# A change to a kernel

A Trainium2 kernel in raw Bass. Each change is traced through the code before it is run; then its result is given, and at the end why.

## The inputs

From the reference program:

~~~python
D_MODEL = 1024
BATCH = 1
SEQ = 1024
DEPTH = 1
N_MIXERS = 2
N_SB_LAYERS = (DEPTH + N_MIXERS - 1) // N_MIXERS
N_NSA_LAYERS = DEPTH // N_MIXERS
N_HEADS = 16
HEAD_DIM = 64
MIX_WIDTH = N_HEADS * HEAD_DIM
N_KV_HEADS = 4
GROUP = N_HEADS // N_KV_HEADS
SB_IN = 3 * MIX_WIDTH
NSA_IN = MIX_WIDTH + 6 * N_KV_HEADS * HEAD_DIM + 3 * N_HEADS
D_FF = ((8 * D_MODEL + 2) // 3 + 255) // 256 * 256
PLE_DIM = 256
Q_BLOCK = 128
REL_BUCKETS = 32
REL_MAX_DIST = 128
CMP_LEN = 32
CMP_STRIDE = 16
CMP_HIDDEN = 256
SEL_LEN = 64
SEL_TOPK = 16
WINDOW = 512
FORCED_SCORE = 100.0
EPS = 1e-6
_first_inputs = first_inputs
_narrow_inputs = first_inputs
EXPAND = 2
D_INNER = EXPAND * D_MODEL
D_CONV = D_INNER // 2
D_RET = D_INNER - D_CONV
RET_HEADS = 4
RET_QK_DIM = 256
RET_V_DIM = D_RET // RET_HEADS
CONV_WIDTH = 31
CHUNK = 128
ROPE_BASE = 10000.0
NORM_EPS = 1e-6
N_IN = 3 * D_CONV + 2 * RET_HEADS * RET_QK_DIM + 2 * D_RET
_first_inputs_2 = second_inputs
CHUNK_3 = 64
def setup_inputs(seed=0):
    out = dict(first_inputs(seed))
    for name, value in second_inputs(seed + 1).items():
        if name != "x":
            out[name + "_2"] = value
    for name, value in third_inputs(seed + 2).items():
        if name != "x":
            out[name + "_3"] = value
    return out
def setup_inputs(seed=0):
    import zlib
    import numpy as np
    out = dict(_drawn_inputs(seed))
    spreads = {}
    factors = {'conv_b_3': 2.71, 'ple_norm_w_3': 4.004}
    for name, (base, spread) in spreads.items():
        noise = np.random.default_rng([zlib.crc32(name.encode()), seed]).standard_normal(out[name].shape)
        drawn = base * np.exp(spread * noise) if base else spread * noise
        out[name] = __import__('jax').numpy.asarray(drawn.astype(out[name].dtype))
    for name, factor in factors.items():
        out[name] = (out[name] * factor).astype(out[name].dtype)
    return out
~~~

## The kernel

This version passes the check below. Parts that the changes do not touch are left out, as marked.

~~~python
from contextlib import ExitStack
import numpy as np
import concourse.bass as bass
from concourse import mybir
P = 128
D = 1024
KT = D // P
T = 1024
HALF = T // 2
F32 = mybir.dt.float32
F32R = mybir.dt.float32r
ACT = mybir.ActivationFunctionType
# ... lines 13 to 21 left out
RET_HEADS, RET_DIM = 4, 256
CHUNKS = T // P
# ... lines 24 to 61 left out
def pair_unit(m, th, paired=True):
# ... lines 63 to 97 left out
RET_ORDER = [("v", 0)] + [x for hd in range(RET_HEADS) for x in
                          [("qk", hd)] + ([("v", hd + 1)] if hd + 1 < RET_HEADS else []) + [("out", hd)]]
# ... lines 100 to 110 left out
RET_SPAN = 256
RET_SPANS = T // RET_SPAN
# ... lines 113 to 157 left out
MATS = ["ident", "after", "upto", "ones", "span_end"]
# ... lines 159 to 171 left out
def squares_added(name, k):
# ... lines 173 to 198 left out
def build(nc, ins, out, last=None):
# ... lines 200 to 203 left out
    ctx = ExitStack()
    with ctx:
        sems = {}
        def S(name):
            if name not in sems:
                sems[name] = ctx.enter_context(nc.semaphore(name))
            return sems[name]
        def sb(name, shape, dt=F32, stack=ctx):
            return stack.enter_context(nc.sbuf_tensor(name, shape, dt))
        def dram(name, shape):
            return nc.dram_tensor(name, shape, F32, kind="Internal").ap()
        banks = [ctx.enter_context(nc.psum_tensor(f"bank{b}", [P, 512], F32)) for b in range(2)]
        with ExitStack() as st:
# ... lines 217 to 220 left out
        mod = sb("mod", [P, 24])
        modg = sb("modg", [P, KT])
        eps = sb("eps", [P, 1])
        with ExitStack() as st:
            own_key = sb("own_key", [P, T], mybir.dt.bfloat16, st)
        dt = sb("dt", [P, CHUNKS, SSD_HEADS])
        da = sb("da", [P, CHUNKS, SSD_HEADS])
        msum = sb("msum", [P, 2 * P])
        with ExitStack() as st:
# ... lines 230 to 235 stand in the diff
        s5c = sb("s5c", [P, 12, S5_PAIRS])
        s5p = sb("s5p", [P, 2, S5_TAU + 1, S5_PAIRS])
        sb("pad_small", [P, 8])
        h = sb("h", [P, KT, T])
        xh = sb("xh", [P, KT, T], F32R)
        xl = sb("xl", [P, KT, T], F32R)
        raw = sb("raw", [P, 2, KT, P])
        wh = sb("wh", [P, 2, KT, P], F32R)
        wl = sb("wl", [P, 2, KT, P], F32R)
        M = {name: mats[:, i, :] for i, name in enumerate(MATS)}
# ... lines 246 to 250 left out
        with ExitStack() as st:
# ... lines 252 to 255 left out
        with ExitStack() as st:
# ... lines 257 to 259 left out
            vtok = sb("vtok", [P, 2, CHUNKS, 2 * P], F32, st)
# ... lines 261 to 264 left out
        with ExitStack() as st:
# ... lines 266 to 270 left out
        with ExitStack() as st:
            pad_mod = sb("pad_mod", [P, 20 * T], F32, st)
            rawm = sb("rawm", [P, KT, 2 * P], F32, st)
        with ExitStack() as st:
# ... lines 275 to 281 left out
        with ExitStack() as st:
# ... lines 283 to 289 left out
        with ExitStack() as st:
            pad_8 = sb("pad_glu", [P, 4 * T], F32, st)
            sv = sb("sv", [P, 2, 2, T], F32, st)
        with ExitStack() as st:
            tabs = sb("tabs", [P, 4, T], F32, st)
            qr = sb("qr", [P, 2, T], F32, st)
            kr = sb("kr", [P, 2, T], F32, st)
            vt = sb("vt", [P, CHUNKS, 2 * P], F32, st)
            ot = sb("ot", [P, 2, T], F32, st)
# ... lines 299 to 304 left out
        with ExitStack() as st:
# ... lines 306 to 311 left out
        with ExitStack() as st:
# ... lines 313 to 325 left out
            dec = sb("dec", [P, 3, CHUNKS, SSD_HEADS], F32, st)
        s5 = h[:, :, :].rearrange("p k t -> p (k t)").rearrange("p (c q b) -> p c q b", c=2, q=S5_PAIRS)
        with ExitStack() as st:
# ... lines 329 to 343 left out
        with ExitStack() as st:
# ... lines 345 to 348 left out
        with ExitStack() as st:
# ... lines 350 to 384 left out
        def ret_unit(kind, hd):
            return units("ret") + RET_UNIT[kind, hd]
# ... lines 387 to 392 left out
        def evicted(eng, unit):
            eng.wait_ge(S(f"bank_free{unit.b % 2}"), unit.half(1))
# ... lines 395 to 513 left out
        def _(pe):
# ... lines 515 to 627 left out
            def norm_sum_wide(name, k):
                last_added = ADDED_TILES[name] - 1
                if k == last_added:
                    pe.wait_ge(S("norm_added"), squares_added(name, k))
# ... lines 632 to 636 left out
                    mm = nc.tensor.matmul(banks[NORM_BANK.get(name, 2) + th][:, :], M["ones"],
                                          x[:, th * HALF:(th + 1) * HALF], start=k == last_added, stop=k == KT - 1)
                    if th or k == KT - 1:
                        mm.then_inc(S("norm_summed"), 1)
            def norm_sum(name, k):
# ... lines 642 to 648 left out
                ones = M["ones"][:, 0:1]
                if k == last_added > 0:
                    pe.wait_ge(S("norm_added"), squares_added(name, k))
# ... lines 652 to 688 left out
                    mm = nc.tensor.matmul(banks[6][:, m:m + 1], msum[:, m * P:(m + 1) * P], M["ones"][:, 0:1],
                                          start=m == 0, stop=True, skip_group_check=True)
# ... lines 691 to 727 left out
            def scores(g, c):
# ... lines 729 to 732 left out
                for th in range(2):
                    evicted(pe, units("attn") + (last_unit - 1 + th))
                for a in range(2):
# ... lines 736 to 738 left out
                    rows = slice(a * HEAD_DIM, (a + 1) * HEAD_DIM)
# ... lines 740 to 742 left out
            def turn_weights(g, c):
                if c not in parts(g):
                    return
                for a in range(2):
# ... lines 747 to 750 left out
                    for q in range(part_width(g, c) // P):
                        s = c * HALF + q * P
                        mm = nc.tensor.transpose(banks[6 + n % 2][:, q * P:(q + 1) * P], ab[:, g % 2, a, s:s + P],
                                                 M["ident"])
                    mm.then_inc(S("at_full"), 1)
            def values(g):
# ... lines 757 to 759 left out
                if i == 0:
                    for u in range(4):
                        evicted(pe, a_unit(("v", j // 2, u)))
                pe.wait_ge(S("at_ready"), parts_before(g + 1))
                t = slice(i % 4 * P, (i % 4 + 1) * P)
                for s in range(i + 1):
                    keys = slice(0, P - 1 if s == i else P)
                    for a in range(2):
                        rows = slice(a * HEAD_DIM, (a + 1) * HEAD_DIM)
# ... lines 769 to 852 left out
                        tile_x(units("conv", i) + 2 * m, panels("conv", i) + m)
                pe.wait_ge(S("h_kept"), 2 * KT)
            def ret_v(hd, half):
                unit, panel = ret_unit("v", hd), ret_panel("v", hd)
                for u in (2 * half, 2 * half + 1):
                    v_unit(unit + u, panel, u)
# ... lines 859 to 866 stand in the diff
                def span(c):
                    return slice(c * RET_SPAN, (c + 1) * RET_SPAN)
                def scores(c):
                    if c == 2:
                        pe.wait_ge(S("rope_done"), n * 8 + 8)
                    o = banks[4 + c % 2]
                    for j in range(2):
                        for k in range(2):
                            mm = nc.tensor.matmul(o[:, 256 * j:256 * j + RET_SPAN - j * P],
                                                  kr[:, k, (2 * c + j) * P:(2 * c + j + 1) * P],
                                                  qr[:, k, c * RET_SPAN + j * P:(c + 1) * RET_SPAN],
                                                  start=k == 0, stop=k == 1, skip_group_check=True)
                    mm.then_inc(S("ret_scores"), 1)
                def turn_keys(c):
                    for j in range(2):
                        for k in range(2):
                            mm = nc.tensor.transpose(banks[3][:, (2 * j + k) * P:(2 * j + k + 1) * P],
                                                     kr[:, k, (2 * c + j) * P:(2 * c + j + 1) * P], M["ident"])
# ... lines 885 to 890 stand in the diff
                    for j in range(2):
                        for m in range(2):
                            mm = nc.tensor.matmul(o[:, m * RET_SPAN + j * P:(m + 1) * RET_SPAN],
                                                  vt[:, 2 * c + j, m * P:(m + 1) * P],
                                                  pt[:, c % 2, 256 * j:256 * j + RET_SPAN - j * P],
                                                  start=j == 0 and m == 0, stop=c == 0 and j == 1,
# ... lines 897 to 899 left out
                def earlier_values(c):
                    pe.wait_ge(S("keys_state_kept"), kept(c - 1, 2))
                    for m in range(2):
                        for k in range(2):
                            mm = nc.tensor.matmul(banks[6 + c % 2][:, m * RET_SPAN:(m + 1) * RET_SPAN],
                                                  ret_state[:, k * RET_DIM + m * P:k * RET_DIM + (m + 1) * P],
                                                  qr[:, k, span(c)], start=False, stop=k == 1, skip_group_check=True)
                    mm.then_inc(S("ret_values"), 1)
                def state(c):
                    pe.wait_ge(S("keys_state_kept"), kept(c, 1))
                    for j in range(2):
                        for k in range(2):
                            mm = nc.tensor.matmul(banks[2][:, k * RET_DIM:(k + 1) * RET_DIM],
                                                  ktok[:, (2 * j + k) * P:(2 * j + k + 1) * P], vt[:, 2 * c + j, :],
                                                  start=c == 0 and j == 0 and k == 0, stop=c == RET_SPANS - 2 and j == 1,
# ... lines 915 to 919 left out
                for c in range(RET_SPANS):
                    values(c)
                    if c:
                        earlier_values(c)
                    if c + 1 < RET_SPANS:
                        state(c)
# ... lines 926 to 937 stand in the diff
                    pe.wait_ge(S("mean_acc"), KT)
# ... lines 939 to 950 stand in the diff
                out_two(ret_unit("out", n), ret_panel("out", n), rh, rl,
                        "conv_ln" if n == RET_HEADS - 1 else None,
                        second=lambda: pe.wait_ge(S("rl_ready"), n * 2 + 2), sums_at=KT - 1)
            if "ret" in run:
                for half in range(2):
                    ret_v(0, half)
                for n in range(RET_HEADS):
                    retention(n)
            def hidden_and_out(name, high, low, sem, norm, in_high=xh, in_low=xl, split=None):
                for kind, i in TURN_ORDER:
# ... lines 961 to 967 left out
                    else:
                        pe.wait_ge(S(sem), i * 4 + 4)
                        s = slice(2 * (i % 2), 2 * (i % 2) + 2)
# ... lines 971 to 976 left out
            if "s5_u" in run:
# ... lines 978 to 988 left out
                for th in range(2):
                    bank_free(units("dt") + th)
                    t = slice(th * HALF, (th + 1) * HALF)
# ... lines 992 to 998 left out
                def dt_turn():
                    for th in range(2):
                        evicted(pe, units("dt") + th)
                    for c in range(CHUNKS):
                        mm = nc.tensor.transpose(banks[2][:, c * SSD_HEADS:(c + 1) * SSD_HEADS],
                                                 dt_rows[:, c * P:(c + 1) * P], M["ident"][0:SSD_HEADS, 0:SSD_HEADS])
                    mm.then_inc(S("dt_step"), 1)
                def dec_sum():
                    pe.wait_ge(S("da_ready"), 1)
                    for r, name in enumerate(("upto", "after", "ones")):
                        mm = nc.tensor.matmul(banks[3][:, r * P:(r + 1) * P], M[name],
# ... lines 1010 to 1023 left out
            def ssd_turn_x(c):
                pe.wait_ge(S(f"f_in{c % 2}"), (c // 2 + 1) * 16)
                for q in range(8):
                    mm = nc.tensor.transpose(banks[q // 4][:, q % 4 * P:(q % 4 + 1) * P], f[:, c % 2, q, :], M["ident"])
                mm.then_inc(S("x_turned"), 1)
            def ssd_turn_b(c):
                if c:
                    pe.wait_ge(S("state_ready"), c + 1)
                for q in range(SSD_GROUPS):
                    mm = nc.tensor.transpose(banks[6][:, q * P:(q + 1) * P], f[:, c % 2, 8 + q, :], M["ident"])
# ... lines 1034 to 1039 left out
            def ssd_decays(c):
                pe.wait_ge(S("mt_ready"), c + 1)
                for q in range(4):
# ... lines 1043 to 1046 left out
                    nc.tensor.matmul(banks[seg_banks[q]][:, :], M["after"],
# ... lines 1048 to 1057 left out
            def ssd_intra(c):
                pe.wait_ge(S("w_masked"), c + 1)
                for hd in range(SSD_HEADS):
                    mm = nc.tensor.matmul(banks[2 + hd // 8][:, hd % 8 * SSD_P:(hd % 8 + 1) * SSD_P], lt[:, hd, :],
                                          xd[:, hd * SSD_P:(hd + 1) * SSD_P], start=False, stop=True,
# ... lines 1063 to 1082 left out
            def ssd_turn_y(c):
                pe.wait_ge(S("ys_ready"), c + 1)
                for q in range(8):
                    mm = nc.tensor.transpose(banks[2 + q // 4][:, q % 4 * P:(q % 4 + 1) * P],
                                             ys[:, q * P:(q + 1) * P], M["ident"])
# ... lines 1088 to 1092 left out
                    mm = nc.tensor.matmul(banks[7][:, :], M["ones"],
                                          sq2[:, :].rearrange("p (g m t) -> p g m t", g=SSD_GROUPS, m=2)[:, :, m, :],
                                          start=m == 0, stop=m == 1)
# ... lines 1096 to 1104 left out
            if "ssd_out" in run:
# ... lines 1106 to 1128 left out
                pe.wait_ge(S("ssd_low"), CHUNKS // 2)
# ... lines 1130 to 1132 left out
                pe.wait_ge(S("ssd_low"), CHUNKS)
# ... lines 1134 to 1145 left out
        def _(act):
# ... lines 1147 to 1151 left out
            def side_high(n):
                act.wait_ge(S("side_in"), 16 * n)
                A(ph[:, :, :], pf[:, :, :], ACT.Copy).then_inc(S("ph_ready"), 1)
            def norm_square(name, k, src=h, tile=None):
                tile = k if tile is None else tile
                if k == 0 and name in ADDED_TILES:
                    act.wait_ge(S("norm_low"), SPLIT0[name])
                    A(acc[:, :], src[:, tile, :], ACT.Square).then_inc(S("norm_square"), 1)
                    return
                added = ADDED_TILES.get(name, 0)
                if k >= 2 and 1 <= k - 2 < added:
                    act.wait_ge(S("norm_added"), squares_added(name, k - 2))
                elif k >= 2:
                    act.wait_ge(S("norm_summed"), SUMMED0[name] + max(k - 1 - max(added - 1, 0), 0))
                A(nb["sq"][:, k % 2, :], src[:, tile, :], ACT.Square).then_inc(S("norm_square"), 1)
# ... lines 1167 to 1201 left out
            def attn_take(key):
# ... lines 1203 to 1212 left out
                else:
# ... lines 1214 to 1216 left out
                    A(vtok[:, i % 2, 2 * u:2 * u + 2, :], banks[u % 2][:, :].rearrange("p (c n) -> p c n", n=2 * P),
                      ACT.Copy).then_inc(S(f"bank_free{u % 2}"), 1)
# ... lines 1219 to 1245 left out
            def take_turned(g, c):
# ... lines 1247 to 1251 left out
                for a in range(2):
                    n = parts_before(g, c) + a
                    act.wait_ge(S("at_full"), n + 1)
                    A(at_[:, a, c * HALF:c * HALF + w], banks[6 + n % 2][:, :w], ACT.Copy).then_inc(S("at_ready"), 1)
# ... lines 1256 to 1268 left out
            for g in range(STEPS):
# ... lines 1270 to 1278 left out
                if g % 4 == 3:
# ... lines 1280 to 1283 left out
                    A(oh[:, j % 2, half * HALF:(half + 1) * HALF], banks[5][:, :], ACT.Copy
                      ).then_inc(S("oh_ready"), 1)
            if "ffn_first" in run:
                for k in range(KT):
                    for th in range(2):
                        evicted(act, a_unit(("half", 7, 2 * k + th)))
# ... lines 1290 to 1296 left out
                def hidden(unit, gh_before, parity, first=False):
                    for m in range(2):
# ... lines 1299 to 1302 left out
                        for th in range(2):
                            evicted(act, unit + (4 * m + pair_unit(1, th, paired)))
                            A(gh[:, parity, m, th * HALF:(th + 1) * HALF], gt[:, th, :], ACT.Copy
# ... lines 1306 to 1322 left out
            def side_take(name, norm):
                for m in range(2 * KT):
                    th = m % 2
                    produced(act, units(name) + m)
                    A(side[:, m // 2, th * HALF:(th + 1) * HALF], banks[th][:, :], ACT.Copy
# ... lines 1328 to 1346 left out
            if "side1" in run:
                for k in range(KT):
                    for th in range(2):
                        evicted(act, units("ffn_last") + (2 * k + th))
# ... lines 1351 to 1359 left out
            def conv_take(n, j, th):
# ... lines 1361 to 1364 left out
                A(sv[:, n % 2, j, th * HALF:(th + 1) * HALF], banks[u.b % 2][:, :], (ACT.Sigmoid, ACT.Copy)[j]
                  ).then_inc(S(f"bank_free{u.b % 2}"), 1)
            def convolution(n):
# ... lines 1368 to 1377 left out
                for m in range(2):
# ... lines 1379 to 1382 left out
                    for th in range(2):
                        evicted(act, unit + (4 + 2 * m + th))
                    act.dma_start(gate_spill[m, n], gates[:, m, :]).then_inc(S("gates_stored"), 16)
            if "conv" in run:
                norm_highs("first_final", "mod", {PAIR_TAKEN[j]: lambda j=j: conv_take(0, j, 0) for j in range(2)})
# ... lines 1388 to 1390 left out
            def ret_v(hd, half, unit=None):
                for u in (2 * half, 2 * half + 1) if unit is None else (2 * half + unit,):
                    produced(act, ret_unit("v", hd) + u)
                    A(vt[:, 2 * u:2 * u + 2, :], banks[u % 2][:, :].rearrange("p (c n) -> p c n", n=2 * P), ACT.Copy
# ... lines 1395 to 1398 left out
            def retention(n):
# ... lines 1400 to 1403 left out
                if n == RET_HEADS - 1:
                    conv_store(KT - 1)
                def kept(c, part):
                    return 2 * (n * (RET_SPANS - 1) + c) + part
                def keep_keys(c):
                    act.wait_ge(S("keys_and_state"), kept(c, 1))
                    A(ktok, banks[3][:, :], ACT.Copy).then_inc(S("keys_state_kept"), 1)
                def keep_state(c):
                    act.wait_ge(S("keys_and_state"), kept(c, 2))
                    A(ret_state, banks[2][:, :], ACT.Copy).then_inc(S("keys_state_kept"), 1)
# ... lines 1414 to 1421 stand in the diff
                        keep_keys(c + 1)
# ... lines 1423 to 1437 stand in the diff
                if n == 0:
                    act.wait_ge(S("conv_stored0"), KT // 2 * 16)
                    act.wait_ge(S("conv_stored1"), (KT // 2 - 1) * 16)
                if n == RET_HEADS - 1:
                    cv_load(CONV_LOADS[2])
                for th in range(2):
                    t = slice(th * HALF, (th + 1) * HALF)
                    for m in range(2):
                        act.wait_ge(S("ry_done"), n * 4 + (2 * th + m + 1))
                        A(rh[:, m, t], ot[:, m, t], ACT.Copy).then_inc(S("rh_ready"), 1)
                    if n + 1 < RET_HEADS:
                        ret_v(n + 1, 1, th)
                if n + 1 < RET_HEADS:
# ... lines 1451 to 1458 left out
            if "ret" in run:
# ... lines 1460 to 1462 left out
                for n in range(RET_HEADS):
                    retention(n)
            if "pw" in run:
# ... lines 1466 to 1469 left out
                def pw_high(i, u):
                    m, th = pair_tile(u, i == 0)
                    evicted(act, turn_unit("pw", "in", i) + u)
                    A(yh[:, 2 * (i % 2) + m, th * HALF:(th + 1) * HALF], yt[:, u % 2, :], ACT.Copy
# ... lines 1474 to 1479 left out
                for i in range(1, 4):
                    for u in (2, 3):
                        evicted(act, turn_unit("pw", "in", i - 1) + u)
# ... lines 1483 to 1488 left out
                for k in range(KT):
                    for th in range(2):
                        evicted(act, last + (2 * k + th))
# ... lines 1492 to 1502 left out
            def spill_tiles(name, first, func, permuted=False, paired=False):
                for i in turns(act, 4):
# ... lines 1505 to 1510 left out
                    for m in range(2):
# ... lines 1512 to 1517 left out
                        for th in range(2):
                            evicted(act, unit + pair_unit(m, th, together))
                        act.dma_start(spills[n * 2 + (first + m)], spill[:, m, :]).then_inc(S(f"spilled{m}"), 16)
            def ssd_steps(c, part):
# ... lines 1522 to 1524 left out
                for hd in range(8 * part, 8 * part + 8):
                    mm = A(mt[:, hd, :], M["upto"], ACT.Copy, scale=da[:, c, hd:hd + 1])
                if part:
                    mm.then_inc(S("mt_ready"), 1)
            if "s5_u" in run:
                norm_highs("second_final", taken={
                    PAIR_TAKEN[m]: lambda m=m: spill_tile(units("s5_u"), m, 0, m, ACT.Copy, True) for m in range(2)})
                spill_tiles("s5_u", 0, ACT.Copy, True, True)
                act.wait_ge(S("h_kept"), 4 * KT)
                act.dma_start(h_spill[:, :, :], h[:, :, :]).then_inc(S("h_moved"), 16)
                def s5_kernel(n):
# ... lines 1536 to 1538 left out
                    for par in range(2):
                        mm = A(gm[:, :, :].rearrange("p (q a) h -> p a q h", a=2)[:, par],
                               banks[6 + par][:, 0:4 * S5_H].rearrange("p (q h) -> p q h", h=S5_H), ACT.Copy)
# ... lines 1542 to 1550 left out
                    for c in range(2):
                        mm = A(w1[:, n % 2, c], banks[2 + c][:, :].rearrange("p (q n) -> p q n", n=P), ACT.Copy)
                    mm.then_inc(S("w1_ready"), 1)
                def s5_inputs(n):
# ... lines 1555 to 1557 left out
                    for c in range(2):
                        mm = A(s5[:, c, 4 * n:4 * n + 4, :], banks[4 + c][:, :].rearrange("p (q b) -> p q b", b=P),
                               ACT.Copy)
# ... lines 1561 to 1574 left out
                def first_tap(e):
                    if e == 0:
                        act.wait_ge(S("zeroed"), 3)
                    for th in range(2):
                        evicted(act, xbc_unit(e) + th)
# ... lines 1580 to 1582 left out
                def take_xbc(e):
                    if e >= 2:
                        act.wait_ge(S("xo_ready"), e - 1)
                    for th in range(2):
                        produced(act, xbc_unit(e) + th)
                        A(xc[:, e % 2, SSD_TAPS - 1 + th * HALF:SSD_TAPS - 1 + (th + 1) * HALF], banks[th][:, :],
                          ACT.Copy).then_inc(S(f"bank_free{th}"), 1)
# ... lines 1590 to 1664 left out
            def ssd_take_b(c):
# ... lines 1666 to 1668 left out
                A(bt[:, :], banks[6][:, :], ACT.Copy).then_inc(S("bt_ready"), 1)
            def ssd_square(c):
# ... lines 1671 to 1673 left out
                A(sq2[:, :], gz[:, :], ACT.Square).then_inc(S("ssd_square"), 1)
# ... lines 1675 to 1704 left out
            if "glu" in run:
                act.wait_ge(S("ssd_low"), CHUNKS)
# ... lines 1707 to 1713 left out
                for k in range(KT):
# ... lines 1715 to 1723 left out
                    A(y5h[:, k, :], yg[:, k % 2, :], ACT.Copy).then_inc(S("yg_high"), 1)
# ... lines 1725 to 1762 left out
        def _(dve):
            V = nc.vector
            steps_done = 0
            def link(ins):
                nonlocal steps_done
                steps_done += 1
                ins.then_inc(S("vector_step"), 1)
                dve.wait_ge(S("vector_step"), steps_done)
            def norm_add(name, k):
# ... lines 1772 to 1774 left out
                if k:
                    dve.wait_ge(S("norm_added"), squares_added(name, k - 1))
# ... lines 1777 to 1839 left out
            def add_tiles(unit, gates=None, half_way=None, norm=None, then=None):
                for n in range(KT):
                    if n == KT // 2 and half_way is not None:
                        half_way()
                    for th in range(2):
                        t = slice(th * HALF, (th + 1) * HALF)
                        produced(dve, unit + (2 * n + th))
                        if gates is None:
                            V.tensor_tensor(h[:, n, t], banks[th][:, :], h[:, n, t], ALU.add
                                            ).then_inc(S(f"bank_free{th}"), 1)
                        else:
                            V.scalar_tensor_tensor(h[:, n, t], banks[th][:, :], gates(n), h[:, n, t],
                                                   ALU.mult, ALU.add).then_inc(S(f"bank_free{th}"), 1)
                    if norm is not None and n:
                        norm_add(norm, n - 1)
                    if then is not None:
                        then(n)
# ... lines 1857 to 1960 left out
            if "ffn_first" in run:
# ... lines 1962 to 1986 left out
                def mod_products(n):
                    dve.wait_ge(S("mod_in"), n * 16 + 16)
                    for k in range(KT):
# ... lines 1990 to 1992 left out
                        else:
                            dve.wait_ge(S("mod_step"), n * 9 + k)
                            mm = V.scalar_tensor_tensor(msum[:, :], rawm[:, k, :], c_, msum[:, :], ALU.mult, ALU.add)
                        mm.then_inc(S("mod_step"), 1)
                def mod_add(n):
                    dve.wait_ge(S("mod_done"), n + 1)
                    c = COLS["ada_b_2"][0]
                    if isinstance(n, int):
                        m_, b_ = mod[:, 2 * n:2 * n + 2], cols[:, c + 2 * n:c + 2 * n + 2]
                    else:
                        m_, b_ = mod[:, bass.ds(n * 2, 2)], cols[:, bass.ds(n * 2 + c, 2)]
                    V.tensor_tensor(m_, banks[6][:, 0:2], b_, ALU.add).then_inc(S("mod_step"), 1)
# ... lines 2005 to 2009 left out
                with dve.Fori(0, TURNS["ffn"]) as i:
# ... lines 2011 to 2014 left out
                    add_tiles(unit + 8)
# ... lines 2016 to 2019 left out
                    add_tiles(unit + 32, then=lambda n: hidden_low(i * 8 + 8, 0, 1, [n // 2 - 1]) if n in (2, 4) else None)
                add_tiles(units("ffn_last"), norm="ple")
            def gate_add(name, g, norm):
                for m in range(2 * KT):
                    t = slice(m % 2 * HALF, (m % 2 + 1) * HALF)
                    evicted(dve, units(name) + m)
# ... lines 2026 to 2028 left out
                    V.tensor_tensor(h[:, m // 2, t], h[:, m // 2, t], sg[:, m % 2, :], ALU.add
# ... lines 2030 to 2040 left out
            if "conv" in run:
                dve.wait_ge(S("mod_step"), 9 * MOD_BATCHES)
                V.scalar_tensor_tensor(modg[:, :], mod[:, 8:16], 1.0, col("norm_g_2", 0, 8), ALU.add, ALU.mult
# ... lines 2044 to 2048 left out
                norm_split("first_final", lambda k: gg[:, k:k + 1], "mod")
# ... lines 2050 to 2053 left out
            def conv_input(n):
# ... lines 2055 to 2057 left out
                for th in range(2):
                    for j in range(2):
                        evicted(dve, unit + pair_unit(j, th, n == 0))
                    o, t = CONV_TAPS - 1 + th * HALF, slice(th * HALF, (th + 1) * HALF)
# ... lines 2062 to 2065 left out
            def conv_tap(n, k, acc, out):
                for th in range(2):
                    t = slice(th * HALF, (th + 1) * HALF)
                    o, a_in = acc(th), apad[:, n % 2, k + th * HALF:k + (th + 1) * HALF]
                    w = col("conv_w_2", n * CONV_TAPS + k)
                    if k == 0:
# ... lines 2072 to 2074 left out
                        V.tensor_scalar(o, a_in, w, col("conv_b_2", n), ALU.mult, ALU.add).then_inc(S("conv_step"), 1)
                        continue
                    dve.wait_ge(S("conv_step"), n * CONV_STEPS + (2 * k - 1 + th))
                    if k < CONV_TAPS - 1:
                        V.scalar_tensor_tensor(o, a_in, w, o, ALU.mult, ALU.add).then_inc(S("conv_step"), 1)
                    else:
                        if 2 <= n < KT - 1:
                            dve.wait_ge(S(f"conv_stored{n % 2}"), n // 2 * 16)
                        V.scalar_tensor_tensor(out(th), a_in, w, o, ALU.mult, ALU.add).then_inc(S("conv_done"), 1)
# ... lines 2084 to 2091 left out
            def conv_added(n, tile):
# ... lines 2093 to 2095 left out
                if n == 1:
                    V.tensor_tensor(conv_sum[:, :], cout[:, 0, :], tile, ALU.add).then_inc(S("mean_acc"), 2)
                    return
                dve.wait_ge(S("mean_acc"), n)
                V.tensor_tensor(conv_sum[:, :], conv_sum[:, :], tile, ALU.add).then_inc(S("mean_acc"), 1)
# ... lines 2101 to 2108 left out
            def ln_center(k):
                tile = LN_TILES[k]
                dve.wait_ge(S(f"pair_in{tile // 2}"), 32)
                for th in range(2):
                    dve.wait_ge(S("mean_sum"), th + 1)
                    c_ = cv[:, tile, th * HALF:(th + 1) * HALF]
                    V.scalar_tensor_tensor(c_, banks[MEAN_BANK + th][:, :], -1.0 / D, c_, ALU.mult, ALU.add
                                           ).then_inc(S("ln_centered"), 1)
            def ln_step(n):
                if LN_FIRST + n < KT:
                    ln_center(LN_FIRST + n)
                if n == 0:
# ... lines 2121 to 2126 stand in the diff
                    u0 = ret_unit("qk", n) + 4 * x
                    cos, sin = tabs[:, 2 * x, :], tabs[:, 2 * x + 1, :]
                    for th in range(2):
                        t = slice(th * HALF, (th + 1) * HALF)
                        produced(dve, u0 + th)
                        V.tensor_tensor(dst[:, 0, t], cos[:, t], banks[th][:, :], ALU.mult)
                        V.tensor_tensor(dst[:, 1, t], sin[:, t], banks[th][:, :], ALU.mult
                                        ).then_inc(S(f"bank_free{th}"), 1)
                    last_taps(2)
                    for th in range(2):
                        t = slice(th * HALF, (th + 1) * HALF)
# ... lines 2138 to 2141 left out
                            dve.wait_ge(S("gates_stored"), 2 * KT * 16)
                        V.tensor_tensor(rt[:, 0, :], sin[:, t], banks[th][:, :], ALU.mult)
                        V.tensor_tensor(rt[:, 1, :], cos[:, t], banks[th][:, :], ALU.mult
                                        ).then_inc(S(f"bank_free{th}"), 1)
                        evicted(dve, u0 + (2 + th))
                        V.tensor_tensor(dst[:, 0, t], dst[:, 0, t], rt[:, 0, :], ALU.subtract
# ... lines 2148 to 2153 stand in the diff
                    dve.wait_ge(S("ret_scores"), n * RET_SPANS + c + 1)
                    if c >= 2:
                        dve.wait_ge(S("ret_values"), n * RET_SPANS + c - 1)
                    V.tensor_tensor(pt[:, c % 2, 0:3 * P], banks[4 + c % 2][:, 0:3 * P], span_mask, ALU.mult
# ... lines 2158 to 2170 stand in the diff
                dve.wait_ge(S("rg_in"), n * 16 + 16)
                for th in range(2):
                    dve.wait_ge(S("r_spread"), n * 4 + 2 * th + 2)
                    t = slice(th * HALF, (th + 1) * HALF)
                    for m in range(2):
                        V.scalar_tensor_tensor(ot[:, m, t], ot[:, m, t], col("ret_gn_g_2", 2 * n + m), banks[2 + th][:, :],
                                               ALU.mult, ALU.mult).then_inc(S("r_scaled"), 1)
                    for m in range(2):
                        dve.wait_ge(S("r_scaled"), n * 4 + (2 * th + m + 1))
                        V.scalar_tensor_tensor(ot[:, m, t], ot[:, m, t], col("ret_gn_b_2", 2 * n + m), rg[:, m, t],
                                               ALU.add, ALU.mult).then_inc(S("ry_done"), 1)
                for th in range(2):
                    t = slice(th * HALF, (th + 1) * HALF)
                    for m in range(2):
# ... lines 2185 to 2191 stand in the diff
            if "pw" in run:
                dve.wait_ge(S("ln_centered"), 2 * KT)
                def pw_gate(i, u):
                    m, th = pair_tile(u, i == 0)
                    unit = turn_unit("pw", "in", i) + u
                    dve.wait_ge(S("cg_in"), i * 16 + 16)
                    produced(dve, unit)
# ... lines 2199 to 2202 left out
                def pw_low(i, u):
                    m, th = pair_tile(u, i == 0)
                    t, y = slice(th * HALF, (th + 1) * HALF), 2 * (i % 2) + m
# ... lines 2206 to 2213 left out
                for kind, i in TURN_ORDER:
                    if kind == "out":
                        add_tiles(turn_unit("pw", "out", i), lambda n: mod[:, 16 + n:17 + n],
                                  norm="second_final" if i == 3 else None,
                                  then=lambda n: pw_last_low(i + 1) if n == 0 and i < 3 else None)
# ... lines 2219 to 2232 left out
            if "s5_u" in run:
# ... lines 2234 to 2241 left out
                def powers(n, first):
                    r = []
                    for c in range(2):
                        q = s5p[:, c, first:first + S5_TAU, 4 * n:4 * n + 4]
                        q = q if first else q[:, ::-1]
                        r.append(q.rearrange("p a q -> p q a").unsqueeze(3).broadcast_to([P, 4, S5_TAU, S5_H]))
                    return r
                def over_tau(t):
                    return [x.unsqueeze(2).broadcast_to([P, 4, S5_TAU, S5_H]) for x in t]
                def s5_kernel(n):
                    if n:
                        dve.wait_ge(S("gm_done"), n)
                    q = [s5c[:, c, 4 * n:4 * n + 4].unsqueeze(2).broadcast_to([P, 4, S5_H]) for c in range(2)]
# ... lines 2255 to 2258 left out
                def s5_local(n):
                    dve.wait_ge(S("s5_local"), n + 1)
                    for q in range(8):
                        d_ = col("s5_D_3", 8 * n + q)
                        mm = V.scalar_tensor_tensor(u5[:, 8 * n + q, :], u5[:, 8 * n + q, :], d_,
                                                    banks[6 + q // 4][:, q % 4 * P:(q % 4 + 1) * P], ALU.mult, ALU.add)
# ... lines 2265 to 2272 left out
                def s5_add(n):
                    dve.wait_ge(S("s5_carried"), n + 1)
                    for par in range(2):
                        y = u5[:, 8 * n + par:8 * n + 8:2, 1:]
                        mm = TT(y, y, banks[4 + par][:, :].rearrange("p (g b) -> p g b", b=P)[:, :, 1:], ALU.add)
# ... lines 2278 to 2280 left out
                def advance(new, old, a, shape, last=False):
# ... lines 2282 to 2286 left out
                    link(TT(new, new, t1, ALU.add))
                    link(TT(new[:, 0], new[:, 0], t2[:, 1], ALU.subtract))
                    mm = TT(new[:, 1], new[:, 1], t2[:, 0], ALU.add)
# ... lines 2290 to 2293 left out
                def within_run(j):
                    shape = [P, 2, S5_PAIRS, S5_RUNS]
                    a = [powers_a[:, c, :, 0:1].unsqueeze(1).broadcast_to(shape) for c in range(2)]
                    advance(runs[:, :, :, :, j], runs[:, :, :, :, j - 1], a, shape)
                def next_run(g):
                    shape = [P, 2, S5_PAIRS, S5_RUN]
                    a = [powers_a[:, c].unsqueeze(1).broadcast_to(shape) for c in range(2)]
                    advance(runs[:, :, :, g, :], runs[:, :, :, g - 1, S5_RUN - 1:S5_RUN].broadcast_to(shape), a, shape,
# ... lines 2302 to 2304 left out
                while m < S5_RUN:
                    last_ = [s5q[:, c, :, m - 1:m].broadcast_to([P, S5_PAIRS, m]) for c in range(2)]
# ... lines 2307 to 2312 left out
                def xbc_taps(e):
                    m = e % 2
                    dve.wait_ge(S("x_first"), e + 1)
                    for k in range(1, SSD_TAPS):
# ... lines 2317 to 2320 left out
                        V.scalar_tensor_tensor(o, a_in, w, o, ALU.mult, ALU.add).then_inc(
                            S("x_step" if k < SSD_TAPS - 1 else "xo_ready"), 1)
                def step_widths():
                    dve.wait_ge(S("dt_step"), 6)
                    V.scalar_tensor_tensor(dt[:, :, :], dt[:, :, :], 0.0, dtmp[:, :, :], ALU.max, ALU.add
                                           ).then_inc(S("dt_step"), 1)
                    dve.wait_ge(S("dt_step"), 7)
                    V.scalar_tensor_tensor(da[:, :, :], dt[:, :, :], -1.0,
                                           expA[:, :].unsqueeze(1).broadcast_to([P, CHUNKS, SSD_HEADS]), ALU.mult,
# ... lines 2330 to 2463 left out
            if "glu" in run:
                dve.wait_ge(S("h_moved"), 32)
                for k in range(KT):
                    for u in (2 * k, 2 * k + 1):
# ... lines 2468 to 2470 left out
                        TT(h[:, m, t], banks[u % 2][:, :], h[:, m, t], ALU.add).then_inc(S(f"bank_free{u % 2}"), 1)
# ... lines 2472 to 2480 left out
                for kind, i in TURN_ORDER:
                    unit = turn_unit("glu", kind, i)
                    if kind == "out":
                        add_tiles(unit, half_way=(lambda: side_low(2)) if i == 3 else None,
                                  norm="ple3" if i == 3 else None,
                                  then=lambda n: glu_low(i + 1, 1) if n == 0 and i < 3 else None)
# ... lines 2487 to 2546 left out
    for kind, hd in RET_ORDER:
# ... lines 2548 to 2603 left out
    for hd in range(RET_HEADS):
# ... lines 2605 to 2624 left out
~~~

## The check

Each version is built for the chip and then run in the instruction-level simulator with its race detector on. The run must end, and the outputs must be finite and agree with the reference within bounds. A version can fail by a data race, a semaphore race, a deadlock, NaN or inf, wrong values, a read of memory that it has not written, or a refusal by the build. The simulator fills memory that was never written with NaN and refuses most reads of bytes that still belong to an earlier tile.

## Change 1, to the kernel above

~~~diff
--- before.py
+++ after.py
@@ -230,6 +230,7 @@
             rv = sb("rv", [P, 6, CHUNKS], F32, st)
             gs = sb("gs", [P, 2, 2, KT], F32, st)
             gg = sb("gg", [P, KT], F32, st)
+            vm = sb("vm", [P, CHUNKS], F32, st)
         dtmp = sb("dtmp", [P, CHUNKS, SSD_HEADS])
         expA = sb("expA", [P, SSD_HEADS])
         cf = sb("cf", [P, KT, 2])
@@ -859,8 +860,6 @@
             def retention(n):
                 for m in range(4):
                     tile_x(ret_unit("qk", n) + 2 * m, ret_panel("qk", n) + m)
-                evicted(pe, ret_unit("v", n) + 2)
-                evicted(pe, ret_unit("v", n) + 3)
                 pe.wait_ge(S("rope_done"), n * 8 + 6)
                 def kept(c, part):
                     return 2 * (n * (RET_SPANS - 1) + c) + part
@@ -885,6 +884,7 @@
                     mm.then_inc(S("keys_and_state"), 1)
                 def values(c):
                     pe.wait_ge(S("p_masked"), n * RET_SPANS + c + 1)
+                    pe.wait_ge(S("v_centered"), n * RET_SPANS + c + 1)
                     if c >= 2:
                         pe.wait_ge(S("o_ready"), n * RET_SPANS + c - 1)
                     o = banks[6 + c % 2]
@@ -926,12 +926,6 @@
                     if c + 2 < RET_SPANS:
                         turn_keys(c + 1)
                         scores(c + 2)
-                pe.wait_ge(S("o_ready"), n * 4 + 4)
-                for th in range(2):
-                    for m in range(2):
-                        mm = nc.tensor.matmul(banks[2 + th][:, :], M["ones"], ot[:, m, th * HALF:(th + 1) * HALF],
-                                              start=m == 0, stop=m == 1)
-                    mm.then_inc(S("ret_sum"), 1)
                 if n + 1 < RET_HEADS:
                     ret_v(n + 1, 0)
                 else:
@@ -939,12 +933,10 @@
                     for th in range(2):
                         nc.tensor.matmul(banks[MEAN_BANK + th][:, :], M["ones"], conv_sum[:, th * HALF:(th + 1) * HALF],
                                          start=True, stop=True).then_inc(S("mean_sum"), 1)
-                pe.wait_ge(S("o_square"), n * 2 + 2)
                 for th in range(2):
-                    for m in range(2):
-                        mm = nc.tensor.matmul(banks[2 + th][:, :], M["ones"], qr[:, m, th * HALF:(th + 1) * HALF],
-                                              start=m == 0, stop=m == 1)
-                    mm.then_inc(S("ret_sum"), 1)
+                    pe.wait_ge(S("squares_added"), n * 2 + th + 1)
+                    nc.tensor.matmul(banks[2 + th][:, :], M["ones"], qr[:, 0, th * HALF:(th + 1) * HALF],
+                                     start=True, stop=True).then_inc(S("ret_sum"), 1)
                 if n + 1 < RET_HEADS:
                     ret_v(n + 1, 1)
                 pe.wait_ge(S("rl_ready"), n * 2 + 1)
@@ -1414,8 +1406,9 @@
                 keep_keys(0)
                 for c in range(RET_SPANS):
                     act.wait_ge(S("ret_values"), n * RET_SPANS + c + 1)
-                    A(ot[:, :, c * RET_SPAN:(c + 1) * RET_SPAN],
-                      banks[6 + c % 2][:, :].rearrange("p (m t) -> p m t", m=2), ACT.Copy).then_inc(S("o_ready"), 1)
+                    t, o = slice(c * RET_SPAN, (c + 1) * RET_SPAN), banks[6 + c % 2][:, :].rearrange("p (m t) -> p m t", m=2)
+                    A(ot[:, :, t], o, ACT.Copy)
+                    A(qr[:, :, t], o, ACT.Square).then_inc(S("o_ready"), 1)
                     if c + 1 < RET_SPANS:
                         keep_state(c)
                     if c + 2 < RET_SPANS:
@@ -1423,15 +1416,12 @@
                 if n == RET_HEADS - 1:
                     for k in CONV_LOADS[:2]:
                         cv_load(k)
-                act.wait_ge(S("o_centered"), n * 4 + 4)
-                for m in range(2):
-                    A(qr[:, m, :], ot[:, m, :], ACT.Square).then_inc(S("o_square"), 1)
                 if n + 1 < RET_HEADS:
                     ret_v(n + 1, 0)
                 load_functions(EXP_AND_LN)
                 for th in range(2):
                     b = banks[2 + th][:, :]
-                    act.wait_ge(S("ret_sum"), n * 4 + th + 3)
+                    act.wait_ge(S("ret_sum"), n * 2 + th + 1)
                     A(b, b, ACT.Ln, bias=eps[:, 0:1], scale=1.0 / RET_DIM).then_inc(S("r_spread"), 1)
                     act.wait_ge(S("r_spread"), n * 4 + 2 * th + 1)
                     A(b, b, ACT.Exp, scale=-0.5).then_inc(S("r_spread"), 1)
@@ -2121,6 +2111,12 @@
                     norm_add("conv_ln", 0)
                 if n + 1 < KT:
                     norm_add("conv_ln", n + 1)
+            def center_values(hd, u):
+                evicted(dve, ret_unit("v", hd) + u)
+                v, mean = vt[:, 2 * u:2 * u + 2, :], vm[:, 2 * u:2 * u + 2]
+                link(V.tensor_reduce(mean, v, mybir.AxisListType.X, ALU.add))
+                V.scalar_tensor_tensor(v, mean.unsqueeze(2).broadcast_to([P, 2, RET_DIM]), -1.0 / RET_DIM, v, ALU.mult,
+                                       ALU.add).then_inc(S("v_centered"), 1)
             def retention(n):
                 dve.wait_ge(S("tabs_in"), n * 16 + 16)
                 for x, dst in enumerate((qr, kr)):
@@ -2148,6 +2144,9 @@
                                         ).then_inc(S("rope_done"), 1)
                         V.tensor_tensor(dst[:, 1, t], dst[:, 1, t], rt[:, 1, :], ALU.add
                                         ).then_inc(S("rope_done"), 1)
+                    if n == 0:
+                        for u in (2 * x, 2 * x + 1):
+                            center_values(0, u)
                     if x == 0:
                         last_taps(2)
                 for c in range(RET_SPANS):
@@ -2158,13 +2157,10 @@
                                     ).then_inc(S("p_masked"), 1)
                     if c + 1 < RET_SPANS:
                         last_taps(TAPS_IN_SPAN)
-                dve.wait_ge(S("o_ready"), n * 4 + 4)
                 for th in range(2):
-                    dve.wait_ge(S("ret_sum"), n * 4 + (th + 1))
-                    for m in range(2):
-                        o = ot[:, m, th * HALF:(th + 1) * HALF]
-                        V.scalar_tensor_tensor(o, banks[2 + th][:, :], -1.0 / RET_DIM, o, ALU.mult, ALU.add
-                                               ).then_inc(S("o_centered"), 1)
+                    t = slice(th * HALF, (th + 1) * HALF)
+                    dve.wait_ge(S("o_ready"), n * RET_SPANS + 2 * th + 2)
+                    V.tensor_tensor(qr[:, 0, t], qr[:, 0, t], qr[:, 1, t], ALU.add).then_inc(S("squares_added"), 1)
                 if n == RET_HEADS - 1:
                     for k in range(LN_FIRST):
                         ln_center(k)
@@ -2185,7 +2181,9 @@
                         dve.wait_ge(S("rh_ready"), n * 4 + (2 * th + m + 1))
                         mm = V.tensor_tensor(rl[:, m, t], ot[:, m, t], rh[:, m, t].bitcast(F32), ALU.subtract)
                     mm.then_inc(S("rl_ready"), 1)
-                add_tiles(ret_unit("out", n), lambda n: mod[:, 16 + n:17 + n], then=ln_step if n == RET_HEADS - 1 else None)
+                add_tiles(ret_unit("out", n), lambda n: mod[:, 16 + n:17 + n],
+                          then=ln_step if n == RET_HEADS - 1 else
+                          lambda k: center_values(n + 1, k // 2) if k % 2 else None)
             if "ret" in run:
                 for n in range(RET_HEADS):
                     retention(n)
~~~

### Trace

1. The hunks in order.
 - `vm` [P, 8] F32 joins the scoped small stack with `rv`, `gs`, `gg`.
 - PE `retention`: two `evicted` waits on v units 2 and 3 are dropped.
 - PE `values(c)`: a wait on `v_centered` is added.
 - PE: the `o_ready` n*4+4 wait and the sums of `ot` into banks 2 and 3 are dropped.
 - PE: the square sums use `qr[:, 0]` only, behind `squares_added`, with one `ret_sum` per half.
 - ACT span loop: a Square from banks 6/7 into `qr` is added and carries `o_ready`. The later Squares and the `o_centered` wait go. `ret_sum` becomes n*2+th+1.
 - DVE: `center_values` is new (`vt`, `vm`, `vector_step`, `v_centered`). It is called in the rope loop for head 0 and from `add_tiles` for later heads.
 - DVE: the centring of `ot` is replaced by adding the two `qr` planes.

2. Is the algebra sound? Each span output is a linear sum of `vt` rows, directly through `pt` or through `ret_state`. Subtracting each token's mean over its 256 values makes the output's mean over 256 features zero. `values` and `state` both read the centred `vt`, so no path keeps the old mean. The variance is then the sum of raw squares times `1.0 / RET_DIM`, as the Ln uses it. The result is equal up to rounding.

3. Shapes of `center_values`: `v` is [P, 2, 256] and `mean` is [P, 2]. The reduction along X gives one sum per token and chunk. The broadcast with a zero step gives [P, 2, 256]; times -1/256 plus `v` is the centred value. Both inputs are F32 in SBUF at partition 0, so the two-input quadrant hazard named by the Trainium skill's VectorE page does not arise. The update is elementwise in place. Same-engine read after write of `vm` goes through `link`, which waits on `vector_step`; that page names such a semaphore among the things that remove the stale read. The builder's parameter order for `tensor_reduce` is not printed.

4. `vm` storage: `rv` 48, `gs` 32 and `gg` 8 floats put `vm` at floats 88 to 95 of the scope. Later allocations such as `dtmp` can reuse those bytes. `dtmp` feeds `step_widths` in the ssd part, after retention. The last `vm` read is in head 2's `add_tiles`, and DVE goes on through head 3 before that part. Each `mean` slice is written by the reduction before it is read, under the name `vm`. Growth is 32 bytes inside a released scope.

5. Is `vt` written before centring? For head 0, `evicted(dve, ret_unit("v", 0) + u)` waits for the ACT copy of the unit. `RET_ORDER` puts v0 before qk0, so these evictions precede the qk units DVE takes. For n+1, `then` at k = 1, 3, 5, 7 calls u = 0, 1, 2, 3. Head n+1's v units precede out n. ACT copies their second half after each half's `rh` copies, which need `ry_done`, which DVE has already issued; each copy also waits in `produced` for PE's unit. No cycle closes here.

6. `v_centered` counts: head 0 gives 1 to 4 and head 1 gives 5 to 8. PE waits at n*4+c+1: 1 for the first, 7 for head 1 span 2, 16 for the last. Span c reads `vt[:, 2 * c + j]`, exactly unit c. `state(c)` follows `values(c)` on PE and inherits the wait. That replaces the dropped `evicted` waits. The in-place write also precedes the next ACT overwrite: DVE to PE by `v_centered`, PE to ACT by `ret_values` n*4+4, then `ret_v(n + 1, 0)`.

7. Can ACT's Square overwrite `qr` that PE still needs? Span c is read by `scores(c)` and `earlier_values(c)`. ACT waits for `ret_values` n*4+c+1, which a matmul after both carries. At c = 1, PE may be running `scores(3)`, but that reads columns 768 to 1023 while the Square writes 256 to 511. At c = 3 no reader is left. The suspicion closes on `qr[:, k, span(c)]` preceding the increment.

8. Does `o_ready` on the second ACT instruction cover the Copy into `ot`? The Trainium skill's PSUM page calls the ScalarE queue strict FIFO. The Copy is ahead of the Square, both read the same bank, and the engine-attached increment fires on completion of the later one. Bank reuse at `values(2)` waits n*4+1 and `values(3)` waits n*4+2, so both reads of span 0 and span 1 are done.

9. Square addition: th=0 waits n*4+2 and reads columns 0 to 511; th=1 waits n*4+4. The add does not overlap later ACT spans. `squares_added` is 1, 2 for head 0 and 7, 8 for head 3, matching PE's n*2+th+1. `ret_sum` now increments twice per head, matching ACT's n*2+th+1; no printed wait still uses four per head.

10. Banks 2 and 3 before the square sums: bank 2's last reader is `keep_state(2)`, awaited in `earlier_values(3)` by `kept(2, 2)`. Bank 3's is `keep_keys(2)`, awaited in `state(2)` by `kept(2, 1)`. The chain afterwards is `ret_sum`, Ln, Exp, `r_spread`, DVE. Next head's rope rewrites `qr` after DVE waited for `r_spread`, which follows the PE read. `ot` is scaled after the `o_ready` n*4+4 wait.

11. The removed PE wait on `o_ready` n*4+4 also stood before later PSUM writes. Next head's `values(0)` into bank 6 waits `p_masked`, which DVE issues after its own `o_ready` n*4+4 wait, so heads 0 to 2 are covered. In head 3, the `mean_sum` matmul writes `banks[MEAN_BANK + th]` before any `squares_added` wait. If `MEAN_BANK` were 6, the ACT reads of spans 2 and 3 would be unordered with it: PE's last `o_ready` wait is n*4+2, and `mean_acc` can be met by taps before DVE's `o_ready` wait. If it is 4, `p_masked` n*4+4 in `values(3)` has released both score banks. The constant is among lines left out, so this point stays open and no fault is shown.

12. Deadlock in the reordered tail: PE issues `ret_v(n + 1, 0)`, then waits `squares_added`; DVE reaches that with only `o_ready`; ACT gives `o_ready` before it copies v units 0 and 1. PE's `ret_v(n + 1, 1)` needs those copies, and ACT does them before waiting `ret_sum`. In head 3 DVE issues the adds before `ln_center` waits `mean_sum`, and `mean_sum` needs only `mean_acc`, made by taps during the spans. All end.

13. Weighing: counts, algebra and in-place buffers close. The riskiest new access is the ACT Square into `qr`, closed by `act.wait_ge(S("ret_values"), n * RET_SPANS + c + 1)`. The residual risk is the mean matmul's bank in head 3, an unseen constant; a bank pair of 6 would make it a data race. The printed lines point to a pass.

Verdict before the run: it passes the check (chance of passing: 66 in 100).

### Result

The version passed the check. It also gave the right result on a Trainium2 chip.

## Why change 1 passed

A near version read memory that it had not written, or went out of bounds:

~~~text
RuntimeError: Attempt to read data for sbuf tensor s5c (id: 22) accessed memory that's potentially conflicting with
  - vm (line 212, 
~~~

From that version to this one:

~~~diff
--- before.py
+++ after.py
@@ -231,9 +231,8 @@
             gs = sb("gs", [P, 2, 2, KT], F32, st)
             gg = sb("gg", [P, KT], F32, st)
+            vm = sb("vm", [P, CHUNKS], F32, st)
         dtmp = sb("dtmp", [P, CHUNKS, SSD_HEADS])
         expA = sb("expA", [P, SSD_HEADS])
         cf = sb("cf", [P, KT, 2])
-        with ExitStack() as st:
-            vm = sb("vm", [P, CHUNKS], F32, st)
         s5c = sb("s5c", [P, 12, S5_PAIRS])
         s5p = sb("s5p", [P, 2, S5_TAU + 1, S5_PAIRS])
~~~

The easiest place to break is where `vm` lives. It is written by `center_values` from head 0's rope loop to head 2's `add_tiles`, in a scope whose bytes later tensors reuse.

In this version `vm` closes the stack of `rv`, `gs` and `gg`: 48 + 32 + 8 floats come first, so it holds floats 88 to 95. `dtmp` is allocated next. Its [P, 8, 16] shape (16 heads, from `range(8 * part, 8 * part + 8)` over two parts) is 128 floats, which covers `vm`, if tensors are packed in the order allocated. The printed read of `dtmp` is in `step_widths`, in the ssd part, after the last `center_values`. Its writer is left out.

The near version gave `vm` its own `ExitStack` just before `s5c`, so `s5c` took the same bytes. The message names exactly that pair: a read of `s5c` in memory conflicting with `vm`. Likely `s5c` was filled before the last `vm` write, though its writer is not printed. Moving the one line `vm = sb("vm", [P, CHUNKS], F32, st)` puts `vm` under `dtmp`, whose printed read comes after the last use of `vm`.

The deciding rule, from the message and the check, is that the simulator refuses most reads of bytes that still belong to another tensor. The scoping code shows who shares them. The new `qr` Squares are held by the `ret_values` wait.

The trace in hindsight. Step 4 decided it: it placed `vm` at floats 88 to 95 under `dtmp`, used later. It did not size `dtmp`, and that tensor's writer is left out.

Step 11 is false in "the ACT reads of spans 2 and 3 would be unordered with it". `earlier_values(3)` waits `kept(2, 2)`, raised by `keep_state(2)`, which ACT issues after span 2's Copy and Square. Only span 3's reads, in bank 7, lack such a wait.

Step 11 also rested on the unseen `MEAN_BANK`. The result settles that doubt for the simulator, and step 3's doubt about `tensor_reduce` parameters. Step 8 takes completion of the Copy from a strict FIFO queue, which is an inference.

To carry over. When a change adds a scratch tensor in a scope that closes at once, find which later allocation takes its bytes and check that neither is read after the other has overwritten it, unless it has been written again first, as when this tensor is first written only after the scratch's last use.
